# A change to a kernel

A Trainium2 kernel in raw Bass. Each change is traced through the code before it is run; then its result is given, and at the end why.

## The inputs

From the reference program:

~~~python
D_MODEL = 1024
BATCH = 1
SEQ = 1024
DEPTH = 1
SSM_WIDTH = D_MODEL // 2
SSM_GROUP = 16
SSM_GROUPS = SSM_WIDTH // SSM_GROUP
SSM_STATE = 64
N_HEADS = 8
HEAD_DIM = 64
ATTN_WIDTH = N_HEADS * HEAD_DIM
KV_DIM = HEAD_DIM
IDX_HEADS = 4
IDX_DIM = 64
INDEX_TOPK = 256
Q_BLOCK = 128
N_BRANCH = 2
D_FF = -(-8 * D_MODEL // (3 * 256)) * 256
RMS_EPS = 1e-6
DT_MIN = 1e-3
DT_MAX = 1e-1
IN_SIZES = (SSM_WIDTH, ATTN_WIDTH, KV_DIM, KV_DIM, IDX_HEADS * IDX_DIM, IDX_DIM, IDX_HEADS, N_BRANCH * D_MODEL)
IN_COLS = sum(IN_SIZES)
IN_SPLITS = tuple(int(s) for s in np.cumsum(IN_SIZES)[:-1])
DEPTH_2 = 2
SSD_HEAD_DIM = 64
SSD_WIDTH = D_MODEL
SSD_HEADS = SSD_WIDTH // SSD_HEAD_DIM
SSD_GROUPS = 4
SSD_STATE = 128
SSD_CONV = 4
SSD_CHUNK = 128
SSD_CONV_CH = SSD_WIDTH + 2 * SSD_GROUPS * SSD_STATE
DA_QK_DIM = 64
DA_V_DIM = 128
DA_HEADS = D_MODEL // DA_V_DIM
DA_QK_WIDTH = DA_HEADS * 2 * DA_QK_DIM
DA_WIDTH = DA_HEADS * DA_V_DIM
REL_BUCKETS = 32
REL_MAX_DIST = 128
def setup_inputs(seed=0):
    out = dict(first_inputs(seed))
    for name, value in second_inputs(seed + 1).items():
        if name != "x":
            out[name + "_2"] = value
    return out
def setup_inputs(seed=0):
    import zlib
    import numpy as np
    out = dict(_drawn_inputs(seed))
    spreads = {}
    factors = {'norm1_g': 3.127,
     'A_re': 8.0,
     'B_re': 3.105,
     'B_im': 3.172,
     'C_re': 3.15,
     'C_im': 3.205,
     'b_glu': 8.0,
     'q_norm_g': 8.0,
     'k_norm_g': 8.0,
     'idx_k_norm_g': 6.019}
    for name, (base, spread) in spreads.items():
        noise = np.random.default_rng([zlib.crc32(name.encode()), seed]).standard_normal(out[name].shape)
        drawn = base * np.exp(spread * noise) if base else spread * noise
        out[name] = __import__('jax').numpy.asarray(drawn.astype(out[name].dtype))
    for name, factor in factors.items():
        out[name] = (out[name] * factor).astype(out[name].dtype)
    return out
~~~

## The kernel

This version passes the check below. Parts that the changes do not touch are left out, as marked.

~~~python
from contextlib import ExitStack
import numpy as np
import concourse.bass as bass
from concourse import mybir
from concourse.alu_op_type import AluOpType as ALU
F32 = mybir.dt.float32
F32R = mybir.dt.float32r
U32 = mybir.dt.uint32
ACT = mybir.ActivationFunctionType
AX = mybir.AxisListType
P = 128
L = 1024
D = 1024
TT = L // P
KD = D // P
NC = 512
EPS = 1e-6
DMA = 16
HUGE = 1e30
class Place:
# ... lines 21 to 28 left out
        for place in self.cleared:
# ... lines 30 to 46 left out
    def sb(self, name, shape, dt=F32, side="left"):
        return self.ctx.enter_context(self.nc.sbuf_tensor(f"{self.tag}_{name}", shape, dt, side=side))
    def ps(self, name, shape, dt=F32):
        return self.ctx.enter_context(self.nc.psum_tensor(f"{self.tag}_{name}", shape, dt))
# ... lines 51 to 68 left out
        self.start, self.per = self.base + self.n, per
# ... lines 70 to 92 left out
def make_identity(nc, ident):
    with Place(nc, "id") as pl:
        zero = pl.sem("zeroed")
        made = pl.sem("made")
        with nc.Block(no_gpsimd_drain=True) as block:
            @block.gpsimd
            def _(pool):
                pool.memset(ident[:, :], 0.0).then_inc(zero, 1)
# ... lines 101 to 104 left out
class FirstChunk:
# ... lines 106 to 109 left out
        assert sum(src.shape[1] for src in loads) == cols
    def load(self, eng, sem):
        at = 0
        for src in self.loads:
            n = src.shape[1]
            eng.dma_start(self.raw[:, :, at:at + n], src.rearrange("(k p) n -> p k n", p=P)).then_inc(sem, DMA)
            at += n
class FirstItems:
    def __init__(self, nc, tag, AT, W, n=2, room=None, shared=None):
        self.n, self.AT, self.W = n, AT, W
        self.spare_sa, self.spare_sw = [], []
        self.place = pl = Place(nc, tag).__enter__()
# ... lines 122 to 134 left out
    def load(self, eng):
        for i in range(self.n):
            eng.dma_start(self.a[:, i, :], self.AT[i * P:(i + 1) * P, 0:NC]).then_inc(self.loaded[i], DMA)
            eng.dma_start(self.w[:, i, :], self.W[i * P:(i + 1) * P, :]).then_inc(self.loaded[i], DMA)
# ... lines 139 to 151 left out
class FirstTiles:
    def __init__(self, AT, W, place, raw_a, raw_w, flat):
        self.n, self.AT, self.W = len(raw_a), AT, W
        self.place, self.flat = place, flat
# ... lines 156 to 159 left out
        self.loaded = [place.sem(f"item_loaded{i}") for i in range(n)]
        self.rounded = place.sem("item_rounded")
        self.split = place.sem("item_split")
    def load(self, eng):
        for i in range(self.n):
            eng.dma_start(self.a[i], self.AT[i * P:(i + 1) * P, 0:NC]).then_inc(self.loaded[i], DMA)
            eng.dma_start(self.w[i], self.W[i * P:(i + 1) * P, 0:NC]).then_inc(self.loaded[i], DMA)
# ... lines 167 to 185 left out
KH = KD // 2
# ... lines 187 to 190 left out
    order = [(name, c) for c in range(2) for name in ("P1", "P2")]
# ... lines 192 to 195 left out
class SevenProducts:
# ... lines 197 to 210 left out
        self.second = begun.w[:, :, :].rearrange("p a n -> p (a n)").rearrange("p (k n) -> p k n", k=KD)
        self.third = self.y[:, 0:2, :].rearrange("p a n -> p (a n)").rearrange("p (k n) -> p k n", k=KD)
        self.w_ld = [pl.sem(f"chunk_loaded{s}") for s in range(2)]
        self.loads, self.order = loads, product_order(chunks)
    def feature(self, p, k):
        return self.y[:, p * HT:(p + 1) * HT, k * P:(k + 1) * P]
    def weights(self, c):
        return self.raw if c % 2 == 0 else self.second if c == 1 else self.third
# ... lines 219 to 229 left out
    def load(self, eng, sem):
        for u, src in enumerate(self.loads):
            eng.dma_start(self.raw[:, :, u * P:(u + 1) * P], src.rearrange("(k p) n -> p k n", p=P)).then_inc(sem, DMA)
# ... lines 233 to 243 left out
def input_norm(nc, tag, x, g, XT, ident, pre, ss):
    with Place(nc, tag) as pl:
# ... lines 246 to 264 left out
        with nc.Block(no_gpsimd_drain=True) as block:
# ... lines 266 to 275 left out
            def _(act):
# ... lines 277 to 294 left out
                act.wait_ge(pre_ld, len(pre.loads) * DMA)
# ... lines 296 to 348 left out
class StateSpace:
# ... lines 350 to 367 left out
    def load(self, eng):
        n = 3 * S_J
        eng.dma_start(self.small[:, 0:3, :], self.src[:, 0:n].rearrange("p (a j) -> p a j", a=3)).then_inc(self.loaded, DMA)
        eng.dma_start(self.BC[:, :, :, :], self.src[:, n:].rearrange("p (a j c) -> p a j c", a=4, c=S_CH)).then_inc(self.loaded, DMA)
# ... lines 372 to 387 left out
def first_projection(nc, tag, XT, segments, pre, ss, kept):
    G, B = 8, 4
    chunks = []
# ... lines 391 to 399 left out
    with Place(nc, tag) as pl:
# ... lines 401 to 407 left out
        out_st = [pl.sem(f"out_stored{b}") for b in range(B)]
# ... lines 409 to 419 left out
        with nc.Block(no_gpsimd_drain=True) as block:
            @block.sync
            def _(sp):
                def load(c):
                    seg, col, width = chunks[c]
                    if c >= 2:
                        sp.wait_ge(split, c - 1)
                    sp.dma_start(raw[:, :, :width], seg[0].rearrange("(k p) n -> p k n", p=P)[:, :, col:col + width]).then_inc(w_ld, DMA)
# ... lines 428 to 559 left out
            def _(pe):
                for i in range(N):
# ... lines 562 to 567 left out
                    split_product(pe, acc[:, i % B, :width], lambda p, k: XT[:, p, k, g * P:(g + 1) * P],
# ... lines 569 to 584 left out
                pl.clear_left(pool)
                link = Link(pool, pool_chain)
                pool.wait_ge(powers, 1)
                for s in range(S_T):
                    ss.cmul(pool, link, (Wn[:, 0, :, s, :], Wn[:, 1, :, s, :]), (cB[:, 0, :, :], cB[:, 1, :, :]),
                            [wide_of(q) for q in pw(S_T - 1 - s)], shape, at0=ss.half)
# ... lines 591 to 597 stand in the diff
    N = NP * KP
    NS, R = 4, 8
    final = XT is None
    F0 = begun.n
    items = [(name, k) for name in REDUCED for k in range(KP)]
# ... lines 603 to 613 stand in the diff
    loads = [0] * N
    for j in range(F0, N):
        loads[j] = 1 + (items[j][0] in ("P1", "P2", "P4")) + 2 * len(early_at.get(j, [])) + (j in late_at) + (j in part_at)
    with Place(nc, tag) as pl:
        y = pl.sb("y", [P, TT, D])
        sq = pl.sb("sq", [P, D]) if room is None else room
# ... lines 620 to 625 left out
        if spare is None:
            spare = pl.sb("sa3", [P, 2, NC], F32R), pl.sb("sw3", [P, 2, NC], F32R)
        sa, sw = begun.sa + [spare[0]], begun.sw + [spare[1]]
        long, short = list(long), list(short)
        extra = 3 * KP - 2 * F0 + 2 * R - len(long) - len(short)
        if extra > 0:
            long += tiles_of(pl.sb("tiles", [P, extra * NC]))
        RA2, RA3 = ([(short or long).pop(0) for _ in range(KP)] for _ in range(2))
        RA = list(begun.a) + [long.pop(0) for _ in range(F0, KP)]
        ring_w = list(begun.w) + [long.pop(0) for _ in range(F0, R)]
        ring_a = [long.pop(0) for _ in range(R)]
# ... lines 637 to 654 left out
        out_st = pl.store_sem("out_stored")
# ... lines 656 to 665 left out
        def rows(k, second):
            return slice((second * KP + k) * P, (second * KP + k + 1) * P)
        def tokens(k, second, late):
            return AT[rows(k, second), late * NC:(late + 1) * NC]
        def weights(name, k):
            if name in ("P1", "P2"):
                return W[rows(k, name == "P2"), 0:NC]
            if name == "P3":
                return W[rows(k, 1), NC:D]
            q = MADE.index(name)
            return TW[k * P:(k + 1) * P, q * NC:(q + 1) * NC]
        def operands(i):
            name, k = items[i]
            s = (i - F0) % R
            return {"P1": RA[k], "P2": ring_a[s], "P6": RA[k], "P5": RA2[k], "P7": RA3[k], "P3": RA[k],
                    "P4": ring_a[s]}[name], ring_w[s]
        def wait_loaded(eng, j):
            eng.wait_ge(item_ld[(j - F0) % R], sum(loads[j % R if j % R >= F0 else j % R + R:j + 1:R]) * DMA)
        def wait_split(eng, name, k):
            if place[name, k] < F0:
                eng.wait_ge(begun.split, place[name, k] + 1)
            else:
                eng.wait_ge(split, place[name, k] + 1 - F0)
        def wait_used(eng, i):
            if i % KP == KP - 1:
                eng.wait_ge(summed, HT * (i // KP + 1))
            else:
                eng.wait_ge(used, i + 1 - i // KP)
        def added_to(name, t):
            return HT * REDUCED.index(name) + t + 1
        with nc.Block(no_gpsimd_drain=True) as block:
            @block.sync
            def _(sp):
# ... lines 699 to 727 stand in the diff
                            sp.dma_start(gb[:, :], g.partition_broadcast(P)).then_inc(g_ld, DMA)
                        else:
                            sp.dma_start(gc[:, :], g.rearrange("(k p) -> p k", p=P),
                                         allow_slow_non_contiguous=True).then_inc(g_ld, DMA)
                    if not final and j == place["P4", 6]:
                        sp.wait_ge(s4, KP)
                        pre.load(sp, pre_ld)
            @block.tensor
            def _(pe):
                for i, (name, k) in enumerate(items):
# ... lines 738 to 742 left out
                    for t in range(HT):
                        if k == 0 and REDUCED.index(name) >= 2:
                            pe.wait_ge(added, added_to(REDUCED[REDUCED.index(name) - 2], t))
                        mm = split_product(pe, acc[:, b, t, :], lambda q, _: sa[s][:, q, t * P:(t + 1) * P],
                                           lambda q, _: sw[s][:, q, :], range(1),
                                           start=k == 0 and name in ("P1", "P2", "P5"), stop=k == KP - 1, skip=True)
                        if k == KP - 1:
                            mm.then_inc(summed, 1)
                    if k < KP - 1:
# ... lines 752 to 765 left out
            def _(act):
                def square(n, t, cols, row, wait):
# ... lines 768 to 770 left out
                    act.activation(sq[:, 0:cols.stop - cols.start], y[:, t, cols], ACT.Square,
                                   accum_out=st[:, row, t:t + 1]).then_inc(squared, 1)
# ... lines 773 to 779 left out
                for i, (name, k) in enumerate(items):
# ... lines 781 to 791 left out
                    if not final and name == "P4" and k >= KP - PARTS:
                        q = k - (KP - PARTS)
                        if q == 0:
                            act.wait_ge(pre_ld, len(pre.loads) * DMA)
                        at = slice(q * KQ, (q + 1) * KQ)
                        act.activation(pre.ws[:, 0, at, :], pre.raw[:, at, :], ACT.Copy).then_inc(pre_hi, 1)
# ... lines 798 to 815 left out
            def _(dve):
                def add(name, t):
                    b, late, right = INTO[name]
                    part = y[:, late * HT + t, right * NC:(right + 1) * NC]
                    if t == 0 and name in ("P1", "P6", "P5", "P4"):
                        wait_loaded(dve, part_of[late, right])
                    dve.wait_ge(summed, HT * REDUCED.index(name) + t + 1)
                    if name in ("P2", "P7", "P3"):
                        dve.wait_ge(added, added_to({"P2": "P1", "P7": "P5", "P3": "P6"}[name], t))
                    dve.tensor_tensor(part, acc[:, b, t, :], part, ALU.add).then_inc(added, 1)
                def token_sums(k):
                    wait_loaded(dve, early_of[k])
                    wait_split(dve, "P1", k)
                    dve.tensor_tensor(RA2[k], RA3[k], RA2[k], ALU.add).then_inc(s1, 1)
                    dve.tensor_tensor(RA3[k], RA3[k], RA[k], ALU.subtract)
                    dve.wait_ge(s1, k + 1)
                    dve.tensor_tensor(RA[k], RA2[k], RA[k], ALU.subtract).then_inc(s2, 1)
                def last_token_sum(k):
                    wait_loaded(dve, late_of[k])
                    wait_split(dve, "P6", k)
                    dve.tensor_tensor(RA[k], RA2[k], RA[k], ALU.subtract).then_inc(s4, 1)
# ... lines 837 to 919 left out
def reduce_tokens_seven(nc, tag, AT, W, res, out, g, begun, turns, X7, W_next):
# ... lines 921 to 924 left out
    F0 = begun.n
    with Place(nc, tag) as pl:
# ... lines 927 to 946 left out
        out_st = [pl.store_sem(f"out_stored{q}") for q in range(2)]
# ... lines 948 to 953 left out
        late = pl.sem("second_half_moved")
# ... lines 955 to 965 left out
        def tokens(a):
            return a.rearrange("p (t n) -> p t n", t=HT)
# ... lines 968 to 972 left out
        with nc.Block(no_gpsimd_drain=True) as block:
            @block.sync
            def _(sp):
                if F0:
                    sp.wait_ge(begun.split, F0)
                for i in range(F0, N):
# ... lines 979 to 982 left out
                    sp.dma_start(a[:, s, :], AT[k * P:(k + 1) * P, p * NC:(p + 1) * NC]).then_inc(ld[s], DMA)
                    sp.dma_start(w[:, s, :], W[k * P:(k + 1) * P, :]).then_inc(ld[s], DMA)
# ... lines 985 to 988 left out
                for u, v in enumerate(W_next):
                    sp.dma_start(X7.second[:, :, u * P:(u + 1) * P], v.rearrange("(k p) n -> p k n", p=P)).then_inc(X7.w_ld[1], DMA)
# ... lines 991 to 1022 left out
            def _(act):
# ... lines 1024 to 1036 left out
                def move_late(i):
                    k = LATE[i]
                    act.wait_ge(turned, KD + i + 1)
                    act.activation(feature(1, k), tokens(pT[:, k, :]), ACT.Copy, scale=gc[:, k:k + 1]).then_inc(late, 1)
                    if k >= KH:
                        act.activation(X7.moving("B22", 0, k - KH), pT[:, k, :], ACT.Copy, scale=gc[:, k:k + 1]).then_inc(b22, 1)
                for i in range(N):
# ... lines 1044 to 1054 left out
                    if p and 2 <= k < 2 + len(PRE):
                        name, src, slot = PRE[k - 2]
                        if k == 2:
                            act.wait_ge(pre_ld, len(X7.loads) * DMA)
                        if name in SUMS:
                            act.wait_ge(pre_sum, {"P6": 2, "P5": 3, "P7": 1}[name])
# ... lines 1061 to 1074 left out
            def _(dve):
# ... lines 1076 to 1123 left out
                for j in range(KH):
                    r11, r12, r22 = feature(0, j), feature(1, j), feature(1, j + KH)
                    dve.wait_ge(late, 2 * j + 2)
# ... lines 1127 to 1130 left out
                    dve.scalar_tensor_tensor(X7.moving("B22", 1, j), pT[:, j + KH, :], gc[:, j + KH:j + KH + 1],
                                             X7.moving("B22", 0, j).bitcast(F32), ALU.mult, ALU.subtract).then_inc(b22_lo, 1)
            @block.gpsimd
            def _(pool):
# ... lines 1135 to 1138 left out
                for i in range(N):
# ... lines 1140 to 1144 left out
                    if i == F0:
                        pool.dma_start(y[:, :, :], res.rearrange("(t p) n -> p t n", p=P)).then_inc(res_ld, DMA)
# ... lines 1147 to 1150 left out
                    if p and 2 <= k < 6:
                        if k == 2:
                            pool.wait_ge(pre_ld, len(X7.loads) * DMA)
                        else:
                            pool.wait_ge(pre_sum, k - 2)
                        X7.add(pool, X7.raw, k - 2).then_inc(pre_sum, 1)
# ... lines 1157 to 1159 left out
def swiglu_up(nc, tag, X7, Wg, Wu, hT, begun, outputs):
    chunks = Wg.shape[1] // P
    order = X7.order
    at = {key: i for i, key in enumerate(order)}
    R = X7.RING
# ... lines 1165 to 1168 left out
    with Place(nc, tag) as pl:
# ... lines 1170 to 1172 left out
        blocks = [(W, TW, k) for W, TW in outputs for k in range(W.shape[0] // P // 2)]
        room = [X7.y[:, 3 + 2 * s:5 + 2 * s, :].rearrange("p a n -> p (a n)").rearrange("p (a n) -> p a n", a=4) for s in range(2)]
# ... lines 1175 to 1180 left out
        b_st = [pl.store_sem(f"block_sums_stored{s}") for s in range(2)]
# ... lines 1182 to 1198 left out
        out_st = [pl.store_sem(f"out_stored{s}") for s in range(2)]
# ... lines 1200 to 1202 left out
        def tokens(a):
            return a.rearrange("p (t n) -> p t n", t=HT)
# ... lines 1205 to 1213 left out
        with nc.Block(no_gpsimd_drain=True) as block:
            @block.sync
            def _(sp):
                def load_blocks(b):
                    W, _, k = blocks[b]
                    KP = W.shape[0] // P // 2
                    if b >= 2:
                        sp.wait_ge(b_st[b % 2], b // 2 * DMA)
                    for q in range(2):
                        sp.dma_start(room[b % 2][:, 2 * q:2 * q + 2, :].rearrange("p a n -> p (a n)"),
                                     W[(q * KP + k) * P:(q * KP + k + 1) * P, :]).then_inc(b_ld[b % 2], DMA)
                def store_sums(b):
                    _, TW, k = blocks[b]
                    sp.wait_ge(b_made, 4 * (b + 1))
                    sp.dma_start(TW[k * P:(k + 1) * P, :], room[b % 2][:, :, :].rearrange("p a n -> p (a n)")).then_inc(b_st[b % 2], DMA)
                for c in range(2, chunks):
                    sp.wait_ge(split, turn[at["P3", c - 2]])
                    for u, v in enumerate((Wgv, Wuv)):
                        sp.dma_start(X7.weights(c)[:, :, u * P:(u + 1) * P], v[:, :, c * P:(c + 1) * P]).then_inc(w_ld[c % 2], DMA)
# ... lines 1233 to 1277 left out
            def _(act):
                def round_operand(i):
# ... lines 1280 to 1283 left out
                    if c and name in SUMS:
                        act.wait_ge(added, 4 * c + {"P6": 2, "P5": 3, "P7": 1, "P3": 4}[name] - 4)
# ... lines 1286 to 1288 left out
                def round_difference(name, j):
                    if name in made:
                        act.wait_ge(made[name], j + 1)
                    act.activation(tokens(X7.moving(name, 0, j)), difference(name, j), ACT.Copy).then_inc(made_hi[name], 1)
# ... lines 1293 to 1297 left out
                def keep_first(c):
                    act.wait_ge(summed, at["P1", c] + 1)
# ... lines 1300 to 1338 left out
            def _(dve):
# ... lines 1340 to 1348 left out
                def next_sums(c, some):
# ... lines 1350 to 1352 left out
                    for q in some:
                        if q:
                            dve.wait_ge(added, 4 * c - 4 + q)
                        X7.add(dve, X7.weights(c), q).then_inc(added, 1)
# ... lines 1357 to 1366 left out
                dve.wait_ge(summed, at["P2", 0] + 1)
# ... lines 1368 to 1385 left out
                for i, (name, c) in enumerate(order):
# ... lines 1387 to 1415 left out
                    turn_of = ("P6", "P5", "P7", "P4", "P3").index(name) if name in ("P6", "P5", "P7", "P4", "P3") else None
# ... lines 1417 to 1419 left out
                    if (name, c) == ("P7", chunks - 1):
                        begun.subtract(dve)
            @block.gpsimd
            def _(pool):
                for j in range(KH):
                    split_difference(pool, "T3", j)
                pl.clear_left(pool)
                for c in range(chunks):
                    pool.wait_ge(h0, c + 1)
                    pool.dma_start(hT[c * P:(c + 1) * P, 0:NC], gate0[:, :]).then_inc(out_st[0], DMA)
                    pool.wait_ge(gate1_out, c + 1)
# ... lines 1431 to 1437 stand in the diff
    with Place(nc, tag) as pl:
        raw = first_raw.rearrange("p (t k) n -> p t k n", t=2)
        w = pl.sb("w", [P, 2, 2, KS, D], F32R)
        y = pl.sb("y", [P, 2, 2, KS, L], F32R)
        g = pl.sb("g", [P, 2, 2, NC])
        part = pl.sb("part", [P, 2, 2, NC])
# ... lines 1444 to 1453 left out
        out_st = [pl.sem(f"out_stored{s}") for s in range(2)]
# ... lines 1455 to 1530 left out
A_H, A_D = 8, 64
# ... lines 1532 to 1538 left out
def sparse_prepare(nc, tag, p1, gains, F, V, wi, ident, ss, kept):
    R = WI0 + I_H - Q0
    NH = A_H + 2
    B = 4
    with Place(nc, tag) as pl:
        row = pl.sb("row", [P, 2, R])
# ... lines 1545 to 1561 left out
        stored = pl.sem("features_stored")
# ... lines 1563 to 1565 left out
        out_st = [pl.sem(f"scan_stored{b}") for b in range(B)]
        with nc.Block(no_gpsimd_drain=True) as block:
            @block.sync
            def _(sp):
                def rows(t):
                    if t >= 2:
                        sp.wait_ge(scaled, t - 1)
                    sp.dma_start(row[:, t % 2, :], p1[t * P:(t + 1) * P, Q0:Q0 + R]).then_inc(ld[t % 2], DMA)
# ... lines 1574 to 1642 left out
            def _(dve):
                link = Link(dve, chain)
                for t in range(TT):
# ... lines 1646 to 1655 left out
                    for q0, n, c, o in ((0, A_H, 0, 0), (A_H, 1, K0 - Q0, 4), (A_H, 1, K0 - Q0, 4.5),
                                        (A_H + 1, 1, KI0 - Q0, 7), (A_H + 1, 1, KI0 - Q0, 7.5)):
                        dst = xs[:, s, :, :].rearrange("p a b -> p (a b)")[:, int(o * P):int(o * P) + n * A_D]
# ... lines 1659 to 1665 left out
                    dve.tensor_tensor(F[:, :, t * P:(t + 1) * P], pT[:, s, :, :],
                                      gc[:, :].unsqueeze(2).to_broadcast([P, 8, P]), ALU.mult).then_inc(stored, 1)
            @block.tensor
            def _(pe):
# ... lines 1670 to 1683 left out
                for t in range(TT):
                    pe.wait_ge(scaled, t + 1)
                    if t >= 2:
                        pe.wait_ge(stored, t - 1)
# ... lines 1688 to 1701 left out
def masks_and_gates(nc, tag, F, wi, M, XT, Wg, gT, constants):
    FIRST = TOPK // P
    CW, G, B = 2 * P, 4, 4
    chunks = Wg.shape[1] // CW
    blocks = list(range(FIRST, TT))
# ... lines 1707 to 1716 left out
    with Place(nc, tag) as pl:
# ... lines 1718 to 1729 left out
        value, probe, enough, level = (word[:, i, :] for i in range(4))
# ... lines 1731 to 1738 left out
        counted = pl.sem("signs_summed")
# ... lines 1740 to 1750 left out
        out_st = [pl.sem(f"out_stored{b}") for b in range(B)]
# ... lines 1752 to 1759 left out
        with nc.Block(no_gpsimd_drain=True) as block:
            @block.sync
            def _(sp):
                def load(c):
                    sp.dma_start(w[:, c % 2, :, :], Wv[:, :, c * CW:(c + 1) * CW]).then_inc(w_ld[c % 2], DMA)
# ... lines 1765 to 1779 left out
            def _(pe):
# ... lines 1781 to 1791 left out
                for c in range(chunks):
                    s = c % 2
                    pe.wait_ge(split, c + 1)
                    for g in range(G):
# ... lines 1796 to 1798 left out
                        split_product(pe, g_acc[:, i % B, :], lambda p, k: ws[:, s, p, k, m * P:(m + 1) * P],
                                      lambda p, k: XT[:, p, k, h * NC:(h + 1) * NC], range(KD)).then_inc(summed, 1)
# ... lines 1801 to 1841 left out
            def _(dve):
# ... lines 1843 to 1856 left out
                for i in range(ROUNDS):
                    if i == 0:
                        dve.tensor_copy(probe, value).then_inc(probed, 1)
                    else:
                        dve.tensor_tensor(probe, value, bits[:, i - 1:i].to_broadcast([P, NB]), ALU.bitwise_xor).then_inc(probed, 1)
# ... lines 1862 to 1883 left out
                for b in ON_ACT:
                    far, up = rel[:, 0, 0:width[b]], rel[:, 1, 0:width[b]]
# ... lines 1886 to 1937 left out
def attend_and_scan(nc, tag, F, V, M, ident, yT, p1, prm, kept, ysT, W_ssm, ahead):
# ... lines 1939 to 1943 left out
    place = {}
# ... lines 1945 to 1954 left out
        S = pl.sb("S", [P, 3, L])
# ... lines 1956 to 1995 left out
        out_st = [pl.store_sem(f"out_stored{q}") for q in range(2)]
# ... lines 1997 to 2405 left out
H2, P2, G2, N2 = 16, 64, 4, 128
X2 = H2 * P2
# ... lines 2408 to 2410 left out
D_H, D_QK, D_V = 8, 64, 128
# ... lines 2412 to 2420 left out
def even_inputs(nc, tag, XT, pre, rest, Wx, Wqk, qkT, Wdt, cw, cb, ident, bcT, xbt, rel_bias, one_hot, skew, far, lam, lam_src, mixer):
    G, B = 8, 4
    chunks = [(W, dst, func, i * NC) for W, dst, func in rest for i in range(W.shape[1] // NC)]
# ... lines 2424 to 2428 left out
    order = [("P1", 0), ("P2", 0)]
# ... lines 2430 to 2433 left out
    R = 5
    FEATURES = X2 // P
    with Place(nc, tag) as pl:
# ... lines 2437 to 2465 left out
        blocks = {"B11": XT[:, :, 0:KH, 0:NC], "B21": XT[:, :, KH:KD, 0:NC], "B12": XT[:, :, 0:KH, NC:L], "B22": XT[:, :, KH:KD, NC:L],
# ... lines 2467 to 2479 left out
        out_st = [pl.store_sem(f"out_stored{b}") for b in range(B)]
# ... lines 2481 to 2493 left out
        row = pl.sem("row_summed")
# ... lines 2495 to 2504 left out
        whole = pl.sem("features_put_together")
# ... lines 2506 to 2523 left out
        PARTS_AT = {"C11": 0, "C22": 1, "C21": 2, "C12": 3}
# ... lines 2525 to 2542 left out
        with nc.Block(no_gpsimd_drain=True) as block:
# ... lines 2544 to 2906 left out
            def _(pool):
# ... lines 2908 to 2932 left out
                def store_parts(c, which):
                    W, col = pairs_of[c]
                    b, n, up, late = PARTS_AT[which], part_no(c, which), which[1] == "2", which[2] == "2"
# ... lines 2936 to 2942 left out
                for i in range(NA):
                    W, dst, func, col = chunks[i // G]
# ... lines 2945 to 2976 left out
class MixerStart:
# ... lines 2978 to 2981 left out
        self.place = pl = Place(nc, tag).__enter__()
# ... lines 2983 to 2998 left out
    def load(self, sp):
        for k, src in self.parameters:
            sp.dma_start(self.hd[:, k, :], src.partition_broadcast(P)).then_inc(self.loaded, DMA)
# ... lines 3002 to 3058 left out
        self.place = pl = Place(nc, tag).__enter__()
# ... lines 3060 to 3089 left out
def ssd_mixer(nc, tag, mixer, attention, xbt, bcT, z, norm_w, ident, yT):
# ... lines 3091 to 3093 left out
    with Place(nc, tag) as pl:
# ... lines 3095 to 3142 left out
        out_st = [pl.sem(f"out_stored{s}") for s in range(2)]
# ... lines 3144 to 3148 left out
        with nc.Block(no_gpsimd_drain=True) as block:
# ... lines 3150 to 3194 left out
            def _(pool):
# ... lines 3196 to 3203 left out
                pool.tensor_copy(unit[:, :], ident[:, :]).then_inc(rounded, 1)
# ... lines 3205 to 3207 left out
                for c in range(NCH):
# ... lines 3209 to 3213 left out
                    pool.tensor_tensor(heads(XD[:, :]), heads(X[c % NS][:, 0:X2]), bc64(hd[:, 3, :]), ALU.mult).then_inc(xk, 1)
# ... lines 3215 to 3337 left out
            def _(dve):
# ... lines 3339 to 3354 left out
                def mean(c):
                    dve.wait_ge(sq, c + 1)
                    dve.tensor_scalar(sm[:, c % 2, 1:2], sm[:, c % 2, 0:1], 1.0 / X2, EPS, ALU.mult, ALU.add).then_inc(mn, 1)
# ... lines 3358 to 3403 left out
def diff_attend(nc, tag, start, far, lam, subln, ident, flip, yT, begun):
    N = 2 * TT
    with Place(nc, tag) as pl:
# ... lines 3407 to 3410 left out
        S = pl.sb("S", [P, 2, 2, L])
        E = pl.sb("E", [P, 2, 2, L])
        W = pl.sb("W", [P, 2, L])
# ... lines 3414 to 3449 left out
        out_st = pl.store_sem("out_stored")
# ... lines 3451 to 3455 left out
        with nc.Block(no_gpsimd_drain=True) as block:
# ... lines 3457 to 3488 left out
            def _(pe):
# ... lines 3490 to 3553 left out
                pe.wait_ge(kept, D_H * TT + 2)
# ... lines 3555 to 3632 left out
            def _(act):
# ... lines 3634 to 3671 left out
                def body(h, s, r, first, last):
                    if first:
                        act.wait_ge(near_ld, D_H * DMA)
# ... lines 3675 to 3690 left out
                        if k == BIAS_STEP and not last:
                            set_bias(h + 1, 1 - s)
                        if k == 4 and last:
                            begun.round(act)
                heads(act, body)
                keep(D_H - 1, 1, TT - 1)
# ... lines 3697 to 3703 stand in the diff
HALVES = [P >> (i + 1) for i in range(LEVELS)]
SUBS = LEVELS + 2
HP = P // 2
def level_masks():
    s = np.arange(P)[:, None]
    parts = []
    for h in HALVES:
        b, t = np.divmod(np.arange(HP), h)
        for later in (1, 0):
            q = b * 2 * h + later * h + t
            parts.append((s // (2 * h) == q[None, :] // (2 * h)) & (s % (2 * h) // h == 1 - later))
    parts.append(s == np.arange(P)[None, :])
    return np.concatenate(parts, axis=1).astype(np.uint16)
def odd_recurrence(nc, tag, XT, W, lower, masks, norm_w, ident, yT, pre, begun, KE):
    C = TT
    CW = 2 * P
    CHUNKS = 2 * R_H
    MW = 2 * LEVELS * HP + P
    Wv = W.rearrange("(k p) n -> p k n", p=P)
    def qf_chunk(h):
        return 0 if h == 0 else 2 * h - 1
    def ig_chunk(h):
        return 2 * h + 2 if h < R_H - 1 else CHUNKS - 1
    def head_of(o):
        if o == 0:
            return 0, 0
        if o == CHUNKS - 1:
            return 1, R_H - 1
        return (0, (o + 1) // 2) if o % 2 else (1, (o - 2) // 2)
    def fill_of(n, j):
        if j < 4:
            return 4 * qf_chunk(n + 1) + j if n + 1 < R_H else None
# ... lines 3736 to 3738 left out
    turns = {}
# ... lines 3740 to 3747 left out
    with Place(nc, tag) as pl:
# ... lines 3749 to 3754 left out
        Q = pl.sb("Q", [P, 2, L])
        F = pl.sb("F", [P, 3, L])
        V = pl.sb("V", [P, 2, C, R_D])
        G = pl.sb("G", [P, 2, C, R_D])
# ... lines 3759 to 3762 left out
        AT = pl.sb("AT", [P, 2, C, P])
# ... lines 3764 to 3809 left out
        out_st = pl.store_sem("out_stored")
# ... lines 3811 to 3820 left out
        def items(step, begin=None):
# ... lines 3822 to 3826 left out
        with nc.Block(no_gpsimd_drain=True) as block:
            @block.sync
            def _(sp):
                def load(o):
                    what, h = head_of(o)
                    if o >= 2:
                        sp.wait_ge(split, o - 1)
                    for i in range(2):
                        col = (2 * what + i) * R_W + h * R_D
                        sp.dma_start(raw[:, :, i * P:(i + 1) * P], Wv[:, :, col:col + P]).then_inc(w_ld, DMA)
# ... lines 3837 to 3843 left out
                def step(n, j):
# ... lines 3845 to 3848 left out
                    if Cs and j == 6:
                        sp.wait_ge(tm, turns["O", n - 2, 1] + 1)
# ... lines 3851 to 3855 left out
                        if n == R_H:
                            sp.wait_ge(summed, 4 * CHUNKS)
                            sp.wait_ge(tr, turns["K", R_H - 1, 1] + 1)
# ... lines 3859 to 3861 left out
            def _(pe):
# ... lines 3863 to 3886 left out
                def step(n, j):
# ... lines 3888 to 3912 left out
                    if B:
                        i = m * C + j
                        if j == 0:
                            pe.wait_ge(moved, 4 * ig_chunk(m) + 4)
                            pe.wait_ge(at, m * SUBS + SUBS)
                            pe.wait_ge(tm, turns["K", m, 1] + 1)
# ... lines 3919 to 3937 left out
            def _(dve):
# ... lines 3939 to 3969 left out
                def step(n, j):
# ... lines 3971 to 4009 left out
                    if B:
# ... lines 4011 to 4018 left out
                        if j == 0 and m >= 2:
                            dve.wait_ge(tr, turns["O", m - 2, 1] + 1)
# ... lines 4021 to 4027 left out
            def _(act):
# ... lines 4029 to 4031 left out
                def evict(g):
# ... lines 4033 to 4035 left out
                    if what == 0:
# ... lines 4037 to 4042 left out
                        dst = Q[:, h % 2, half * NC:(half + 1) * NC] if q < 2 else F[:, h % 3, half * NC:(half + 1) * NC]
                        act.activation(dst, acc[:, g % 2, :], ACT.Copy).then_inc(moved, 1)
# ... lines 4045 to 4051 left out
                def move(key, dst):
                    k = turns[key]
                    act.wait_ge(tr, k + 1)
                    if key[0] == "O":
                        act.activation(dst[:, 0::2, :], pK[:, 0::2, :], ACT.Copy, scale=nw[:, :])
                        act.activation(dst[:, 1::2, ::-1], pK[:, 1::2, :], ACT.Copy, scale=nw[:, :]).then_inc(tm, 1)
                    else:
                        act.activation(dst, pK[:, :, :], ACT.Copy).then_inc(tm, 1)
# ... lines 4060 to 4116 left out
            def _(pool):
# ... lines 4118 to 4127 left out
                def begin():
                    pool.memset(AT[:], 0.0).then_inc(zeroed, 1)
# ... lines 4130 to 4141 left out
                def step(n, j):
# ... lines 4143 to 4146 left out
                    if A and j == 0:
                        if n:
                            pool.wait_ge(tr, turns["K", n - 1, 1] + 1)
# ... lines 4150 to 4158 left out
                    g = fill_of(n, j)
                    if g is not None and g // 4 + 1 < CHUNKS:
                        if g % 4 == 1:
                            rounded_part(g // 4 + 1)
                        if g % 4 == 2:
                            rest_part(g // 4 + 1)
                    if Pn and j == C - 1:
# ... lines 4166 to 4172 stand in the diff
GATE_AT = V_AT + D
def build_program(nc, a, out):
    def scratch(name, *shape):
        return nc.dram_tensor(name, shape, F32, kind="Internal").ap()
    p1 = scratch("first_projection", L, WI0 + I_H)
    kept = {"E": scratch("scan_decays", P, S_E), "m8": scratch("scan_radius", P, S_J), "CP": scratch("scan_out", P, S_CP),
            "WT": scratch("scan_in", P, 2 * S_J * P), "K": scratch("scan_kernels", S_CH, S_GROUPS, P)}
    gT = scratch("gates", 2 * D, L)
    ysT, yaT, mT = scratch("y_ssm", S_W, L), scratch("y_att", A_H * A_D, L), scratch("merged", D, L)
    x1, hT, x2 = scratch("x1", L, D), scratch("hidden", a["w_ffn_gate"].shape[2], L), scratch("x2", L, D)
    z = scratch("z", L, X2)
    xbt, bcT = scratch("x_b", L, 2 * X2), scratch("b_c", 2 * G2 * N2, L)
    qkT = tuple(nc.dram_tensor(n, (2 * D, L), F32R, kind="Internal").ap() for n in ("q_k_hi", "q_k_lo"))
    vg, skew = scratch("v_g", L, 2 * D), scratch("skew", P * D_H * SKEW)
    yT, x3 = scratch("y_even", 2 * D, L), scratch("x3", L, D)
    yhT = scratch("y_odd", R_W, L)
    TW = [scratch(f"weight_sums_{n}", a[n].shape[1] // 2, 4 * NC) for n in ("w_ffn_down", "even_w_out_2", "odd_w_out_2")]
    Place.left = []
    with ExitStack() as ctx:
        ident = ctx.enter_context(nc.sbuf_tensor("ident", [P, P], F32))
        make_identity(nc, ident)
        s5 = {n: a[n][0] for n in ("D_skip", "w_glu", "b_glu")}
        w = a["w_in"][0]
        with ExitStack() as first:
            XT = first.enter_context(nc.sbuf_tensor("l0_XT", [P, 2, KD, L], F32R, side="right"))
            late = Place(nc, "l0s").__enter__()
            with Place(nc, "l0w") as pw:
                pre = FirstChunk(pw, NC, [w[:, 0:NC]])
                ss = StateSpace(pw, late, a["s_parameters"])
                input_norm(nc, "l0_norm", a["x"][0], a["norm1_g"][0], XT, ident, pre, ss)
                first_projection(nc, "in", XT, ((w[:, 0:2 * NC], p1[:, 0:2 * NC], False, ACT.Copy),
                                                (w[:, 2 * NC:WI0 + I_H], p1[:, 2 * NC:WI0 + I_H], False, ACT.Copy)), pre,
                                 ss, kept)
            merge_place = Place(nc, "merge_first").__enter__()
            F = merge_place.sb("F", [P, 8, L])
            with Place(nc, "att") as pa:
# ... lines 4209 to 4211 left out
                sparse_prepare(nc, "ap", p1, (a["q_norm_g"][0], a["k_norm_g"][0], a["idx_k_norm_g"][0]), F, V, wi, ident, ss, kept)
                late.close()
                masks_and_gates(nc, "am", F, wi, M, XT, w[:, WI0 + I_H:], gT,
# ... lines 4215 to 4217 left out
                attend_and_scan(nc, "aa", F, V, M, ident, yaT, p1, s5, kept, ysT, a["w_proj_ssm"][0], ahead)
        begun = FirstItems(nc, "out1_first", mT, a["w_out"][0], 1)
# ... lines 4220 to 4222 left out
        raw_w = tiles_of(begun.w[:, :, :].rearrange("p a n -> p (a n)"))
        following = FirstTiles(hT, a["w_ffn_down"][0], down_place, tiles_of(begun.a[:, :, :].rearrange("p a n -> p (a n)")) + raw_w[3:],
                               raw_w[:3], down_place.sb("split", [P, 6 * D], F32R, side="right"))
        with Place(nc, "ffn") as pl:
            chunks = a["w_ffn_gate"].shape[2] // P
            X7 = SevenProducts(pl, begun, following, [a[n][0][:, 0:P] for n in ("w_ffn_gate", "w_ffn_up")], chunks)
# ... lines 4229 to 4235 stand in the diff
        far = dif.sb("far", [P, D_H])
        lam = dif.sb("lam", [P, 1])
        flip = dif.sb("flip", [P, P])
        early = Place(nc, "ssd_early").__enter__()
        first_loads = early.sb("first", [P, 2 * G2 * P + XB2])
        with Place(nc, "l1_room") as pl:
            room = tiles_of(pl.sb("tiles", [P, 56 * NC]))
        with Place(nc, "l1") as pl:
            XT = pl.sb("XT", [P, 2, KD, L], F32R)
# ... lines 4245 to 4251 stand in the diff
                               first_loads, xbt, bcT)
            even_inputs(nc, "even", XT, pre, (
                (e[:, Z_AT:XBC_AT], z, ACT.Silu),
                (e[:, GATE_AT:GATE_AT + D], vg[:, D:2 * D], ACT.Silu),
                (e[:, V_AT:GATE_AT], vg[:, 0:D], ACT.Copy)),
                e[:, XBC_AT:DT_AT], e[:, QK_AT:V_AT], qkT, e[:, DT_AT:QK_AT],
                a["conv_w_2"][0], a["conv_b_2"][0], ident, bcT, xbt, a["rel_bias_2"], a["one_hot"], skew,
# ... lines 4259 to 4261 left out
        begun = FirstTiles(yT, a["even_w_out_2"][0], out2_place, raw[:3], raw[3:], out2_place.sb("split", [P, 6 * D], F32R, side="right"))
        attention = AttentionStart(nc, "da_first", qkT, vg, skew)
        ssd_mixer(nc, "ssd", mixer, attention, xbt, bcT, z, a["ssd_norm_w_2"][0], ident, yT[0:X2, :])
        early.close()
        stored = diff_attend(nc, "da", attention, far, lam, a["subln_w_2"][0], ident, flip, yT[X2:X2 + D, :], begun)
        attention.close()
        o = a["odd_w_in_2"][0]
        with Place(nc, "l2_room") as pl:
            room = tiles_of(pl.sb("tiles", [P, 44 * NC]))
        with Place(nc, "l2") as pl:
            XT = pl.sb("XT", [P, 2, KD, L], F32R)
            pre = FirstChunk(pl, 2 * P, [o[:, 0:P], o[:, R_W:R_W + P]])
            reduce_blocks(nc, "out2", yT, a["even_w_out_2"][0], TW[1], x2, x3, a["norm_w_2"][1], begun, None,
                          room[:32], room[32:], (ident, flip), XT, pre, stored)
# ... lines 4276 to 4278 left out
            raw_w = tiles_of(pre.raw[:, :, :].rearrange("p k n -> p (k n)"))
            flat = XT[:, :, :, :].rearrange("p a k l -> p (a k l)")
            begun = FirstTiles(yhT, a["odd_w_out_2"][0], Place(nc, "out3_first").__enter__(), tiles_of(KE) + raw_w[3:], raw_w[:3],
                               flat[:, 0:6 * D])
            stored = odd_recurrence(nc, "hg", XT, o, a["hgrn_lower_bounds_2"], a["level_masks"], a["hgrn_norm_w_2"][0], ident,
# ... lines 4284 to 4312 left out
~~~

## The check

Each version is built for the chip and then run in the instruction-level simulator with its race detector on. The run must end, and the outputs must be finite and agree with the reference within bounds. A version can fail by a data race, a semaphore race, a deadlock, NaN or inf, wrong values, a read of memory that it has not written, or a refusal by the build. The simulator fills memory that was never written with NaN and refuses most reads of bytes that still belong to an earlier tile.

## Change 1, to the kernel above

~~~diff
--- before.py
+++ after.py
@@ -591,7 +591,7 @@
 MADE = ("P5", "P7", "P4", "P6")
 REDUCED = ("P1", "P2", "P6", "P5", "P7", "P3", "P4")
 INTO = {"P1": (0, 0, 0), "P2": (1, 0, 0), "P6": (0, 0, 1), "P5": (1, 1, 1), "P7": (0, 1, 1), "P3": (1, 0, 1), "P4": (0, 1, 0)}
-def reduce_blocks(nc, tag, AT, W, TW, res, out, g, begun, spare, long, short, turns=None, XT=None, pre=None, after=(), room=None):
+def reduce_blocks(nc, tag, AT, W, TW, res, out, g, begun, spare, long, short, turns=None, XT=None, pre=None, after=(), sums_stored=(), room=None):
     K = W.shape[0]
     KP = K // P // 2
     NP = len(REDUCED)
@@ -603,11 +603,11 @@
     place = {item: i for i, item in enumerate(items)}
     early_at, sums_at, late_at, last_at = {}, {}, {}, {}
     for k in range(KP):
-        early_at.setdefault(F0 + 2 + (3 * k) // 2, []).append(k)
-        sums_at.setdefault(F0 + 4 + (3 * k) // 2, []).append(k)
+        early_at.setdefault(F0 + 4 + (3 * k) // 2, []).append(k)
+        sums_at.setdefault(F0 + 6 + (3 * k) // 2, []).append(k)
         late_at[place["P5", k] + R] = k
         last_at[place["P3", k] - 3] = k
-    part_at = {place["P1", KP // 2]: (0, 0), place["P6", 0]: (0, 1), place["P5", 0]: (1, 1), place["P7", 0]: (1, 0)}
+    part_at = {place["P2", 0]: (0, 0), place["P6", 0]: (0, 1), place["P5", 0]: (1, 1), place["P7", 0]: (1, 0)}
     early_of = {k: j for j, some in early_at.items() for k in some}
     late_of = {k: j for j, k in late_at.items()}
     part_of = {part: j for j, part in part_at.items()}
@@ -699,29 +699,37 @@
                 sp.wait_ge(begun.split, F0)
                 def load(j, dst, src):
                     sp.dma_start(dst, src).then_inc(item_ld[(j - F0) % R], DMA)
-                for j in range(F0, F0 + R):
-                    load(j, ring_w[j - F0], weights(*items[j]))
-                for stored, value in after:
-                    sp.wait_ge(stored, value)
+                waits = list(after)
+                def load_tokens(j, dst, k, second, late):
+                    while waits and waits[0][0] <= second * KP + k:
+                        sp.wait_ge(*waits.pop(0)[1:])
+                    load(j, dst, tokens(k, second, late))
                 whole = res.rearrange("(t p) n -> p t n", p=P)
                 for j in range(F0, N):
                     name, k = items[j]
                     if j >= F0 + R:
                         wait_split(sp, *items[j - R])
-                        load(j, ring_w[(j - F0) % R], weights(name, k))
+                    if j == place["P6", 0]:
+                        assert not waits
+                        for stored, value in sums_stored:
+                            sp.wait_ge(stored, value)
                     if name == "P1":
-                        load(j, RA[k], tokens(k, 0, 0))
+                        load_tokens(j, RA[k], k, 0, 0)
+                    load(j, ring_w[(j - F0) % R], weights(name, k))
                     if name == "P2":
-                        load(j, ring_a[(j - F0) % R], tokens(k, 1, 0))
+                        load_tokens(j, ring_a[(j - F0) % R], k, 1, 0)
                     if name == "P4":
-                        load(j, ring_a[(j - F0) % R], tokens(k, 1, 1))
+                        load_tokens(j, ring_a[(j - F0) % R], k, 1, 1)
                     for q in early_at.get(j, []):
-                        load(j, RA3[q], tokens(q, 0, 1))
-                        load(j, RA2[q], tokens(q, 1, 1))
+                        load_tokens(j, RA3[q], q, 0, 1)
+                        load_tokens(j, RA2[q], q, 1, 1)
                     if j in late_at:
-                        load(j, RA2[late_at[j]], tokens(late_at[j], 1, 0))
+                        load_tokens(j, RA2[late_at[j]], late_at[j], 1, 0)
                     if j in part_at:
                         t, n = part_at[j]
+                        for _, stored, value in waits:
+                            sp.wait_ge(stored, value)
+                        waits.clear()
                         load(j, y[:, t * HT:(t + 1) * HT, n * NC:(n + 1) * NC], whole[:, t * HT:(t + 1) * HT, n * NC:(n + 1) * NC])
                     if j == place["P7", KP // 2]:
                         if final:
@@ -1431,7 +1439,8 @@
                     pool.tensor_tensor(up1[:, :], up1[:, :], gate1[:, :], ALU.mult).then_inc(h1, 1)
                     pool.wait_ge(h1, c + 1)
                     pool.dma_start(hT[c * P:(c + 1) * P, NC:2 * NC], up1[:, :]).then_inc(out_st[1], DMA)
-    return [(out_st[s], chunks * DMA) for s in range(2)] + [(b_st[s], len(range(s, len(blocks), 2)) * DMA) for s in range(2)]
+    hidden_stored = [(row, out_st[s], n * DMA) for row, n in ((0, chunks - 1), (chunks - 1, chunks)) for s in range(2)]
+    return hidden_stored, [(b_st[s], len(range(s, len(blocks), 2)) * DMA) for s in range(2)]
 def merge_branches(nc, tag, ysT, yaT, Ws, Wa, gT, mT, begun, first_raw, ahead):
     KS = 4
     G = 2 * KD
@@ -3697,7 +3706,7 @@
                 root(D_H - 1, 1)
                 for i in range(PIECES):
                     move_head(D_H - 1, i, i % 2)
-    return [(out_st, D_H * DMA)]
+    return [(X2 // P, out_st, (D_H - 1) * DMA), (X2 // P + D_H - 1, out_st, D_H * DMA)]
 R_H, R_D = 16, 128
 R_W = R_H * R_D
 LEVELS = 7
@@ -4166,7 +4175,7 @@
                         pool.wait_ge(bs, n + 2)
                         exponents(n + 1, 0)
                 items(step, begin)
-    return [(out_st, R_H * DMA)]
+    return [(0, out_st, (R_H - 1) * DMA), (R_H - 1, out_st, R_H * DMA)]
 Z_AT, XBC_AT, DT_AT = 0, X2, X2 + XB2 + G2 * N2
 QK_AT = DT_AT + H2
 V_AT = QK_AT + 2 * D
@@ -4229,7 +4238,7 @@
             reduce_tokens_seven(nc, "out1", mT, a["w_out"][0], a["x"][0], x1, a["norm2_g"][0], begun, (ident, ident), X7,
                                 [a[n][0][:, P:2 * P] for n in ("w_ffn_gate", "w_ffn_up")])
             out1_first, begun = begun, following
-            stored = swiglu_up(nc, "up", X7, a["w_ffn_gate"][0], a["w_ffn_up"][0], hT, begun,
+            stored, sums_stored = swiglu_up(nc, "up", X7, a["w_ffn_gate"][0], a["w_ffn_up"][0], hT, begun,
                                list(zip((a["w_ffn_down"][0], a["even_w_out_2"][0], a["odd_w_out_2"][0]), TW)))
         e = a["even_w_in_2"][0]
         dif = ctx.enter_context(Place(nc, "dif"))
@@ -4245,7 +4254,7 @@
             pre = FirstChunk(pl, NC, [e[:, Z_AT:Z_AT + NC]])
             spare = out1_first.sw[0][:, :, :].rearrange("p a n -> p (a n)")[:, 0:D].rearrange("p (a n) -> p a n", a=2)
             reduce_blocks(nc, "down", hT, a["w_ffn_down"][0], TW[0], x1, x2, a["norm_w_2"][0], begun, (out1_first.sa[0], spare),
-                          room[:32], room[32:], (ident, ident), XT, pre, stored, first_loads[:, 0:D])
+                          room[:32], room[32:], (ident, ident), XT, pre, stored, sums_stored, first_loads[:, 0:D])
             begun.close()
             out1_first.close()
             mixer = MixerStart(nc, "ssd_first", a["dt_bias_2"][0], a["A_log_2"][0], a["D_skip_2"][0],
~~~

### Trace

1. The diff, hunk by hunk.
- `reduce_blocks` signature: `sums_stored=()` goes in between `after` and `room`.
- `early_at` and `sums_at` move two items later. `part_at` for (0, 0) moves from `place["P1", KP // 2]` to `place["P2", 0]`.
- The sync loop loses the `ring_w` preload and the blanket wait on `after`. It gains `load_tokens`, which waits by row block, a wait on `sums_stored` at P6, and a flush before the first `y` part.
- `swiglu_up` returns two lists, `hidden_stored` as triples (row, sem, value) and the `b_st` pairs.
- `diff_attend` and `odd_recurrence` return triples.
- The caller unpacks two values, and the "down" call passes `sums_stored` before `first_loads[:, 0:D]`.

2. Argument binding. "down" passes `(ident, ident), XT, pre, stored, sums_stored, first_loads[:, 0:D]`, which bind to turns, XT, pre, after, sums_stored, room. "out2" ends at `stored`, so room is None and sums_stored is empty. The "out3" call lies in the unprinted tail.

3. Sizes. D_FF is 11 * 256 = 2816, so "down" has KP = 11 and 22 row blocks. "out2" and "out3" have K = 2048 and KP = 8. For "out2", `raw[:3]` gives F0 = 3, and `raw_w[:3]` suggests three items for the others too.

4. Do the row waits cover each DRAM read in "down"? The list is (0, s0, 21*16), (0, s1, 21*16), (21, s0, 22*16), (21, s1, 22*16). The first token load is j = 3, row 3, and pops both row-0 entries. Chunks 0 to 20 have then landed in both column halves. Row 21 is KP + 10, loaded first by P2 with k = 10 at j = 21. At j = 11 the key `place["P2", 0]` runs `for _, stored, value in waits`, so the full counts are met ten items earlier. The first column half of rows 0 to 2 comes from `begun.load`, which the diff leaves alone, and their second half from the early loads, at j = 7 and later, behind row 3's wait. Covered.

5. "out2": `X2 // P` = 8, so the entries are (8, 7*16) and (15, 8*16). Rows 3 to 7 load with no wait. Who wrote them? `ssd_mixer(..., yT[0:X2, :])`, whose `out_st` are plain `pl.sem`, not `store_sem`, and which the old `after` list never named either. Its drain is not printed, but `begun` also reads these rows of yT during `diff_attend`, ahead of `reduce_blocks`. Row 8 is first read at j = 7 (early k = 0, `tokens(0, 1, 1)`) and pops 7*16. At j = 8 P2 reads row 8, and the flush takes 8*16. Row 15 comes at j = 15. Heads 0 to 6 are rows 8 to 14, so the mapping fits.

6. "out3": (0, 15*16) is popped at row 3, and (15, 16*16) at the flush at j = 8. Sound on rows.

7. Could the count 21*16 be met by a mixture of stores 21 and 22? The Trainium skill's DMA page warns that two DMAs in flight on one semaphore can fill a lower wait. In `swiglu_up` each half stores from one unindexed buffer, `gate0[:, :]` or `up1[:, :]`. Chunk 21 cannot be computed into it until the store of chunk 20 has read it, and `out_st[s]` can tell. So store 22 is issued after 21*16 is reached; the wait line itself is unprinted. `diff_attend` and `odd_recurrence` use one `out_st` for all heads. A reuse of staging that relies on that one count needs the same serial order, though their lines are left out.

8. TW reads. `weights` touches TW only for P5, P7, P4, P6, the earliest being P6 with k = 0 at j = 2*KP = 22. The wait on `sums_stored` stands before `load(j, ring_w[...], weights(name, k))` in the same trip. No prefetch reaches P6 sooner, since each item loads on its own j. For "out2" and "out3" the sums were stored in the same `swiglu_up`, and "down" has waited for them. `assert not waits` at 2*KP holds because the flush ran at KP.

9. Semaphore counts. `loads[j]` is built from `early_at`, `late_at` and `part_at` themselves, so it follows the moves. Keys of `part_at` are 11, 22, 33, 44, distinct. For "down", j = 11 holds ring_w, ring_a, the early pairs due there and the part, each counted. Slot reuse: at j the queue does `wait_split(sp, *items[j - R])`, and item j - R splits only after the full slot count, so a later load cannot fill an earlier count. Order inside a slot (RA before ring_w) does not matter to a sum.

10. Deadlock? Sums for k are made at F0 + 6 + 3k//2, two items after their loads. For KP = 11, k = 10: load at 22, sums at 24, P6 needs it at 32. For KP = 8, k = 7: load 17, sums 19, P6 at 23. k = 0: sums at 9, with P1 k = 0 split long before. `add("P1", 0)` waits for the part at j = KP, which SP issues once item KP - 8 is split; that split precedes the add. No cycle.

11. Is P1's RA[k] overwritten too early? `late_at` and P5 are unmoved; RA2[k] and RA3[k] are written first by the early loads. The sums still wait on `early_of`, now derived from the moved keys.

12. The remaining question is SBUF reuse. The old blanket wait also ordered every new tile after the last stores' reads of their staging buffers (`store_sem` outlives its place). Now RA, ring_a, RA2, RA3 and, through the splits, sa3 and sw3 can be written while the last hidden or head store still reads, or while the last `b_st` stores still read X7.y. `y` is protected from the hidden and head stores by the flush at `place["P2", 0]`. In the old version the first eight ring_w loads were already ahead of the wait, into `begun.w` and room tiles, so a part of the room was already written early. Whether RA tiles or sa3 land on `gate0`, `up1`, the block-sum rooms or the head staging depends on allocations left out, so no overlap can be shown.

13. Clears. `clear_left(pool)` clears left-over semaphores in a later block; whether `reduce_blocks` itself does so is unprinted. A clear of `out_st` or `b_st` inside it would need to follow SP's later waits.

14. Weighing. Rows, counts, TW order and slots all close. The riskiest new access is the early tile writes beside in-flight stores; for `y` the flush closes it against `after`, while for the other tiles the addresses are not visible. A data race there is the leading alternative, with a semaphore race second. The forecast is a pass with moderate confidence.

Verdict before the run: it passes the check (chance of passing: 62 in 100).

### Result

The version passed the check. It also gave the right result on a Trainium2 chip.

## Why change 1 passed

A near version failed with a data race:

~~~text
RaceCondition: Single-core race (core 0)
WRITE(down_y) without proper synchronization with prior op READ(ffn_y) that updates up_out_stored1 to 352, but this WRITE only waited on up_out_stored1 >= 336 since its last clear or decrement (64 increments before that are not counted). Both are SDMA packets (numbered per (queue, engine) ring, over the whole run, in the order their producers registered them): prior is packets on SWDGE queue 0 (qPoolDynamic) engines 0,1,2,3,4,5,6,7,8,9,10,11,12,13,14,15 (#62 on engine 0); current is packets on HWDGE queue of SP (qSPDynamicHW) engines 0,1,2,3,4,5,6,7,8,9,10,11,12,13,14,15 (#402 on engine 0): di [cut]
[cut]
~~~

From that version to this one:

~~~diff
--- before.py
+++ after.py
@@ -728,4 +728,7 @@
                     if j in part_at:
                         t, n = part_at[j]
+                        for _, stored, value in waits:
+                            sp.wait_ge(stored, value)
+                        waits.clear()
                         load(j, y[:, t * HT:(t + 1) * HT, n * NC:(n + 1) * NC], whole[:, t * HT:(t + 1) * HT, n * NC:(n + 1) * NC])
                     if j == place["P7", KP // 2]:
~~~

The place that could most easily have broken is the first load into `y` in "down", since the blanket wait on every hidden store, which stood before the loop, is gone. `hidden_stored` asks for (22 − 1)·16 = 336 from row 0 and for 22·16 = 352 only from row 21. Taking F0 = 3, as `raw_w[:3]` suggests, row 3 pops the 336 entries; row 21 is first loaded at j = 21, by P2 with k = 10. The part (0, 0) goes into `y` at `place["P2", 0]`, j = 11, so a row wait alone leaves the last store unordered.

The near version lacked only `for _, stored, value in waits:`, its wait and `waits.clear()`. The message names that fault: WRITE(down_y) against READ(ffn_y), whose store takes `up_out_stored1` to 352, while the write had waited only for 336. With the lines, SP waits for 352 on both semaphores before it issues the load. The rule, from the message, is that a write which nothing else orders after an earlier read must wait for the count that the read's completion reaches. The Trainium skill's DMA page adds that only the full increment shows a transfer has finished. Row waits guard the data read from DRAM; the flush guards the bytes of `y` that the hidden stores read.

TW reads stay ordered by the `sums_stored` wait at `place["P6", 0]`, j = 22.

The trace in hindsight. The forecast was right. Step 12 decided it, with step 4's recount: `y` is closed by the flush, the pair that the near version's message names. One statement in step 12 is false: the old wait "also ordered every new tile". The eight `ring_w` loads, `for j in range(F0, F0 + R)`, stood before it, as the same step then says. Step 5 is also wrong that `begun` reads "these rows", 3 to 7: `FirstTiles.load` reads rows 0 to n - 1, which are rows 0 to 2 with F0 = 3, so it says nothing about the order of rows 3 to 7.

Steps 4, 7, 9, 12 and 13 rested partly on left-out lines: who loads rows 0 to 2, what serialises the stores, where a slot's count is waited on, the addresses of RA, sa3 and the staging tiles, and the clears. The pass settles for this program that the detector found no race or semaphore race there; it does not show which unseen line orders them.

To carry over. When one wait on all earlier stores is split into waits per row, check separately each SBUF tile that reuses the stores' source bytes: unless something else orders its first write after the stores' reads, that write needs the stores' final count, even where the rows loaded so far need a smaller one.
